# A change to a kernel

A Trainium2 kernel in raw Bass. Each change is traced through the code before it is run; then its result is given, and at the end why.

## The inputs

From the reference program:

~~~python
D_MODEL = 2048
BATCH = 1
SEQ = 256
DEPTH = 2
CHUNK = 64
N_MIXERS = 2
N_A = (DEPTH + N_MIXERS - 1) // N_MIXERS
N_B = DEPTH // N_MIXERS
NORM_EPS = 1e-6
SGU_BLOCK = 128
SGU_WIDTH = 2 * D_MODEL
SGU_GROUPS = 16
SGU_GROUP_DIM = SGU_WIDTH // SGU_GROUPS
MLA_HEADS = 16
Q_LORA_RANK = 448
KV_LORA_RANK = 512
QK_NOPE_DIM = 128
QK_ROPE_DIM = 64
V_HEAD_DIM = 128
MLA_WIDTH = MLA_HEADS * V_HEAD_DIM
ROPE_THETA = 10000.0
Q_BLOCK = 128
DEPTH_2 = 1
HG_HEADS = 8
HG_KDIM = 128
HG_VDIM = 128
HG_QF = HG_HEADS * HG_KDIM
HG_WIDTH = HG_HEADS * HG_VDIM
HG_CHUNK = 64
AT_HEADS = 16
AT_KV_HEADS = 2
AT_HEAD_DIM = 64
AT_GROUP = AT_HEADS // AT_KV_HEADS
AT_WIDTH = AT_HEADS * AT_HEAD_DIM
AT_KV_WIDTH = AT_KV_HEADS * AT_HEAD_DIM
WINDOW = 128
BLOCK = 128
D_FF = 4 * D_MODEL
EPS = 1e-6
SPLIT_SIZES = (HG_QF, HG_QF, HG_WIDTH, HG_WIDTH, AT_WIDTH, AT_KV_WIDTH, AT_KV_WIDTH, D_MODEL, D_MODEL)
D_IN = sum(SPLIT_SIZES)
_drawn_inputs = setup_inputs
def setup_inputs(seed=0):
    out = dict(first_inputs(seed))
    for name, value in second_inputs(seed + 1).items():
        if name != "x":
            out[name + "_2"] = value
    return out
def setup_inputs(seed=0):
    import zlib
    import numpy as np
    out = dict(_drawn_inputs(seed))
    spreads = {}
    factors = {'ada_b': 2.765,
     'sgu_norm_g': 5.411,
     'sgu_b_s': 4.506,
     'mla_q_norm_g': 7.779,
     'mla_kv_norm_g': 3.465,
     'q_norm_2': 3.831,
     'k_norm_2': 5.216,
     'sinks_2': 27.317}
    for name, (base, spread) in spreads.items():
        noise = np.random.default_rng([zlib.crc32(name.encode()), seed]).standard_normal(out[name].shape)
        drawn = base * np.exp(spread * noise) if base else spread * noise
        out[name] = __import__('jax').numpy.asarray(drawn.astype(out[name].dtype))
    for name, factor in factors.items():
        out[name] = (out[name] * factor).astype(out[name].dtype)
    return out
~~~

## The kernel

This version passes the check below. Parts that the changes do not touch are left out, as marked.

~~~python
from collections import namedtuple
from contextlib import ExitStack, contextmanager
import concourse.bass as bass
import numpy as np
from concourse import mybir
ALU = mybir.AluOpType
ACT = mybir.ActivationFunctionType
F32 = mybir.dt.float32
F32R = mybir.dt.float32r
BF16 = mybir.dt.bfloat16
U32 = mybir.dt.uint32
AX = mybir.AxisListType.X
P = 128
T = 2
S = 256
D = 2048
KT = D // P
W2 = 4096
NB = 512
EPS = 1e-6
# ... lines 21 to 28 left out
C_ID, C_TRI, C_ROPE, C_MASK, C_DIST, C_SLOPE, C_SIN, C_EVEN, C_END = 0, 128, 256, 512, 896, 1280, 1296, 1552, 1554
A_C, A_PRE, A_POST, A_MIX, A_FFN, A_KVG, A_ROWS = 0, 16, 48, 80, 96, 112, 116
B_ADA, B_BS, B_QG, B_ROWS = 0, 96, 112, 116
def constants():
# ... lines 33 to 53 left out
    def __init__(self, base=0):
        self.base, self.each, self.turn = base, 0, None
# ... lines 56 to 61 left out
        self.raw, self.chunk, self.acc, self.stg, self.tg, self.ada, self.nrm, self.dv, self.ac, self.po, self.head, self.swa, self.hg, self.sq, self.kept, self.bsq, self.sums, self.read, self.parts = self.by.values()
# ... lines 63 to 72 left out
        c.turn, c.base = None, start[k] + n_turns * c.each
# ... lines 74 to 143 left out
OPENING_SLABS = opening_slabs()
# ... lines 145 to 164 left out
TURN_AFTER = (6, 10, 14, 17)
Place = namedtuple("Place", "slot landed half part frees pair item")
def ffn_plan():
# ... lines 168 to 171 left out
    for kind, c, b in FFN_UNITS:
        chunks, slabs = (BLOCK_CHUNKS, BLOCK_SLABS) if kind == "last" else (PAIR_CHUNKS, PAIR_SLABS)
        names = [s if s in "ab" else f"{s}{k // 2}" for s, k in chunks]
        last = {s: max(i for i, name in enumerate(names) if name == s) for s in slabs}
# ... lines 176 to 183 left out
        for i, ((s, k), name) in enumerate(zip(chunks, names)):
# ... lines 185 to 200 left out
def build(nc, d, out):
    ctx = ExitStack()
    with ctx:
        def sb(name, shape, dt=F32):
            return ctx.enter_context(nc.sbuf_tensor(name, shape, dt))
        def sem(name):
            return ctx.enter_context(nc.semaphore(name))
        cst = sb("cst", [P, C_END])
        va, vb = sb("va", [P, A_ROWS]), sb("vb", [P, B_ROWS])
        mod = sb("mod", [P, 2, 48])
        cond = sb("cond", [P, KT])
        hscale = sb("hscale", [P, KT])
        gpost = sb("gpost", [P, KT])
        gate_t = sb("gate_t", [KT, P])
        gate_out = nc.dram_tensor("gate_out", (2, KT, P), F32, kind="Internal").ap()
# ... lines 216 to 220 left out
        ss, var, sd, rstd = (sb(k, [P, T]) for k in ("ss", "var", "sd", "rstd"))
        bss = sb("bss", [P, T, 4])
        xss = sb("xss", [P, T, 4])
        early = sb("early", [P, 1])
# ... lines 225 to 227 left out
        a_hi = ctx.enter_context(nc.sbuf_tensor("a_hi", [P, KT, S], F32R, align_bytes=2 * CW))
        a_lo = ctx.enter_context(nc.sbuf_tensor("a_lo", [P, KT, S], F32R, align_bytes=2 * CW))
        hi = ctx.enter_context(nc.sbuf_tensor("hi", [P, CHUNKS, CW], F32R, align_bytes=2 * CW))
        lo = ctx.enter_context(nc.sbuf_tensor("lo", [P, CHUNKS, CW], F32R, align_bytes=2 * CW))
        x = sb("x", [P, T, D])
        v = sb("v", [P, T, W2])
        with nc.sbuf_tensor("y", [P, T, D], F32) as y:
# ... lines 235 to 239 left out
        tf = sb("tf", [P, 2, NB])
        acc, acc_s, acc_b = sb("acc", [P, NB]), sb("acc_s", [P, NB]), sb("acc_b", [P, NB])
        with nc.sbuf_tensor("ws", [P, 16, P], F32) as ws, nc.sbuf_tensor("wt", [P, 16, P], F32) as wt, \
                nc.sbuf_tensor("gain", [P, W2], F32) as gain:
            xt = gain[:, :].rearrange("p (k s) -> p k s", k=KT)
        with ExitStack() as over:
# ... lines 246 to 260 left out
            nrm = ov("nrm", [P, 3, T, 18])
            w_nm, w_sum, w_es, w_rec = (ov(k, [P, 2, T]) for k in ("w_nm", "w_sum", "w_es", "w_rec"))
            h_n = ov("h_n", [P, 3, T])
        b_hi = ctx.enter_context(nc.sbuf_tensor("b_hi", [P, KT, S], F32R, align_bytes=2 * CW))
        b_lo = ctx.enter_context(nc.sbuf_tensor("b_lo", [P, KT, S], F32R, align_bytes=2 * CW))
        h_q, h_f, kdup = h_qf[:, 0, :, :], h_qf[:, 1, :, :], h_qf
        oml, lb = tf[:, :, :].rearrange("p a b -> p (a b)"), stage[:, :, :].rearrange("p a b -> p (a b)")
        h_d = acc[:, :].rearrange("p (a b) -> p a b", a=2)
        grow = v[:, 0, 0:D]
        block_junk = tf[:, :, :].rearrange("p a b -> p (a b)").bitcast(BF16)
# ... lines 271 to 273 left out
        turned_x = tf[:, :, :].rearrange("p a (b e s) -> p (a b) e s", b=2, e=2)
# ... lines 275 to 280 left out
        m_t2, m_kr_odd = tf[:, 0, 0:S], tf[:, 1, 0:S]
        sums = cst[:, C_ROPE:C_SLOPE].rearrange("p (k s) -> p k s", k=4)
        first_kept, shared = acc_b[:, :], tf[:, 1, :]
        shared_12, shared_22 = acc[:, :], acc_s[:, :]
        ident = cst[:, C_ID:C_ID + P]
        tri = cst[:, C_TRI:C_TRI + P]
        ps = ctx.enter_context(nc.psum_tensor("ps", [P, 8, NB], F32))
        landed = [sem(f"raw_landed{k}") for k in range(RAWS)]
# ... lines 289 to 294 stand in the diff
        acc_turned, ada_parted, quarters_ready = sem("acc_turned"), sem("ada_parted"), sem("quarters_ready")
        t_turned, t_kept, t_hi, t_lo = (sem(k) for k in ("t_turned", "t_kept", "t_hi", "t_lo"))
        n_ss, n_var, n_sd, n_rstd, n_out = (sem(k) for k in ("n_ss", "n_var", "n_sd", "n_rstd", "n_out"))
        v_ready, ln_done, sp_turned, sp_kept, sp_mixed, vm_act, vm_vec = (sem(k) for k in ("v_ready", "ln_done", "sp_turned", "sp_kept", "sp_mixed", "vm_act", "vm_vec"))
        gain_cols, gate_turned, x_updated = sem("gain_cols"), sem("gate_turned"), sem("x_updated")
        dv_step, po_step = sem("dv_step"), sem("po_step")
        c_ready, kr_kept = sem("c_ready"), sem("kr_kept")
        m_qn_kept, m_kn_kept, m_v_kept, m_roped, m_scored, m_maxed, m_exped, m_turned, m_ptk, m_pv, m_rcp, m_out = (
            sem(k) for k in ("m_qn_kept", "m_kn_kept", "m_v_kept", "m_roped", "m_scored", "m_maxed", "m_exped", "m_turned", "m_ptk", "m_pv", "m_rcp", "m_out"))
        y_ready = sem("y_ready")
        q_cur, w_scored, w_maxed, w_exped, w_scaled, w_turned, w_ptk, w_pv, w_out = (
            sem(k) for k in ("q_cur", "w_scored", "w_maxed", "w_exped", "w_scaled", "w_turned", "w_ptk", "w_pv", "w_out"))
        h_in, h_fg, h_log, h_turned, h_cumk, h_diff, h_exp, h_prod, h_amm, h_am, h_ktk, h_upd, h_st, h_om, h_sq, h_v1, h_sd1, h_done = (
            sem(f"h_{k}") for k in ("in", "fg", "log", "turned", "cumk", "diff", "exp", "prod", "amm", "am", "ktk", "upd", "st", "om", "sq", "v1", "sd1", "done"))
        q_ss, q_sd, q_normed, q_turned, q_kept = (sem(k) for k in ("q_ss", "q_sd", "q_normed", "q_turned", "q_kept"))
        stored, ws_landed, ln_scaled = sem("stored"), sem("ws_landed"), sem("ln_scaled")
        vu_done = sem("vu_done")
        block_sq, gate_kept, y_gated = sem("block_sq"), sem("gate_kept"), sem("y_gated")
        gate_written, gate_landed = sem("gate_written"), sem("gate_landed")
        half_done, x_done = sem("half_done"), sem("x_done")
        xt_kept, rounded, scales, centred = sem("xt_kept"), sem("rounded"), sem("scales"), sem("centred")
        lb_diff, lb_exp, h_gn, h_kf = (sem(k) for k in ("lb_diff", "lb_exp", "h_gn", "h_kf"))
        wt_zero, h_a_zero = sem("wt_zero"), sem("h_a_zero")
        lb_ready = sem("lb_ready")
        w_mixed, x_mixed, x_mixed_hi, x_mixed_lo, p1_kept, up_relu = (
            sem(k) for k in ("w_mixed", "x_mixed", "x_mixed_hi", "x_mixed_lo", "p1_kept", "up_relu"))
# ... lines 321 to 326 left out
        def load(sp, n, *parts):
# ... lines 328 to 330 left out
            for place, source, adds in parts:
                sp.dma_start(place(raw[:, k, :]), source).then_inc(landed[k], adds)
# ... lines 333 to 335 left out
        def sp_block(sp, n, w, col, k0=0, slabs=4, ada=None, half=0):
# ... lines 337 to 340 left out
        def sp_pairs(sp, n, w, col, n_turns, k0=0, slabs=4, ada=None):
            for i in range(n_turns):
                for b in range(2):
                    a = None if ada is None else (ada[0], i * NB + ada[1])
                    sp_block(sp, n, w, i * (2 * NB) + (col + b * NB), k0, slabs, a, b)
        @block.sync
# ... lines 347 to 356 stand in the diff
                (ra[A_FFN:A_FFN + 16], d["norm_ffn_2"].rearrange("a (r q) -> (a r) q", q=P)),
                (ra[A_KVG:A_KVG + 4], d["mla_kv_norm_g"].rearrange("a (r q) -> (a r) q", q=P)),
                (rb[B_ADA:B_ADA + 96], d["ada_b"].rearrange("a (r q) -> (a r) q", q=P)),
# ... lines 360 to 371 stand in the diff
                        rows_w = w.rearrange("(k p) n -> p k n", p=P)[:, 2 * c0.group:2 * c0.group + 4, bass.ds(first_col(c0.block), NB)]
                        load(sp, n, (whole(), rows_w, LAND))
                    else:
                        load(sp, n, *((lambda s, e=e: whole()(s)[:, 2 * e:2 * e + 2, :], kslab(w, c.group, first_col(c.block), NB, 2), LAND // 2)
                                      for e, c in enumerate((c0, c1))))
                elif slab[0] == "a":
                    load(sp, n, *((lambda s, e=e: whole()(s)[:, :, e * S:(e + 1) * S], kslab(ada0, slab[2], e * D + slab[1] * S, S), LAND // 2)
                                  for e in range(2)))
                else:
                    load(sp, n, (whole(), kslab(ada0, slab[1], 8 * NB), LAND))
            wo = d["sgu_w_out"][0]
            for j, (m, col, k0) in enumerate(((w, 2 * W2, 0), (w, D, 0), (w, 2 * W2 + D, 0), (wo, 0, 0), (wo, 0, 4))):
# ... lines 384 to 425 left out
            for r in range(len(chunks) // 2):
                parts = [p for e in range(2) for p in head_parts(*chunks[2 * r + e], e)]
                adds = [LAND - 16 * (len(parts) - 1)] + [16] * (len(parts) - 1)
                load(sp, n, *((place, source, add) for (place, source), add in zip(parts, adds)))
# ... lines 430 to 438 left out
            for half in range(2):
                for i in range(4):
# ... lines 441 to 444 left out
                    sp_block(sp, n, w, i * NB + (5376 + half * D))
# ... lines 446 to 449 left out
            for slot, free, kind, c, b, s in FFN_LOADS:
                slab_read(sp, free - RAWS - 1)
                if kind == "last":
                    to, source = whole(), kslab(w_down, 4 * c + int(s[1]), b * NB)
                else:
                    w, k0, col = (w_up, 0, c * D + b * 2 * NB) if kind == "up" else (w_out2 if kind == "out" else w_down, 4 * c, b * 2 * NB)
                    if s in "ab":
                        to, source = whole(2, 2 * NB), kslab(w, 2 * k0 + "ab".index(s), col, 2 * NB, 2)
                    else:
                        to, source = whole(), kslab(w, k0 + 1 + int(s[1]), col + (s[0] == "q") * NB)
                sp.dma_start(to(raw[:, slot, :]), source).then_inc(landed[slot], LAND)
# ... lines 461 to 464 left out
            for t, at in ((0, slice(D - NB, D)), (1, slice(D - NB, D - NB // 2))):
# ... lines 466 to 500 left out
        def act_result(act, n, dst, func=ACT.Copy, aset=None, width=NB, normed=False):
            act.wait_ge(chunk_used, n.chunk.at(CHUNKS))
            if normed:
                act.wait_ge(n_rstd, n.nrm.base)
            for t in range(T):
# ... lines 506 to 509 left out
                nc.scalar.activation(to, ps[:, 2 * s + t, 0:width], func, scale=rstd[:, t:t + 1] if normed else 1.0).then_inc(acc_free, 1)
# ... lines 511 to 568 left out
        def act_squares(act, n, src, ready=None):
            for t in range(T):
# ... lines 571 to 573 left out
                if n.sq.base or t:
                    act.wait_ge(n_ss, n.sq.base + t)
                nc.scalar.activation(junk[:, 0:one.shape[-1]], one, ACT.Square, accum_out=ss[:, t:t + 1]).then_inc(n_ss, 1)
            n.sq.base += 2
        def act_root(act, n):
            act.wait_ge(n_var, n.nrm.base + 1)
            if n.nrm.base:
                act.wait_ge(n_rstd, n.nrm.base)
            nc.scalar.activation(sd[:, :], var[:, :], ACT.Sqrt).then_inc(n_sd, 1)
            n.nrm.base += 1
        def act_split(act, n, groups, dst, w=P, scale=None, modulated=False, fresh=False, bank=4):
            for g in range(groups):
                if modulated:
                    n.kept.base += 1
                    act.wait_ge(t_kept, n.kept.base)
                    source = tf[0:w, n.tg.base % 2, :]
                else:
                    act.wait_ge(t_turned, n.tg.base + 1)
                    source = ps[0:w, bank + n.tg.base % 2, :]
# ... lines 593 to 601 left out
        def act_tile_root(act, n, t):
            act.wait_ge(n_var, n.nrm.base + 1)
            act.wait_ge(n_rstd, n.nrm.base)
            nc.scalar.activation(sd[:, t:t + 1], var[:, t:t + 1], ACT.Sqrt).then_inc(n_sd, 1)
            n.nrm.base += 1
        def act_tile_square(act, n, t, s):
            act.wait_ge(block_sq, n.bsq.at(1))
            act.wait_ge(n_ss, n.sq.base)
            nc.scalar.activation(tile_junk[:, 0:NB], ps[:, 2 * s + t, :], ACT.Square, accum_out=bss[:, t, 3:4]).then_inc(block_sq, 1)
            n.bsq.base += 1
        def act_x_square(act, n, t, b, updated):
            act.wait_ge(x_updated, updated)
            act.wait_ge(n_ss, n.sq.base - b % 2)
            nc.scalar.activation(tile_junk[:, b % 2 * NB:(b % 2 + 1) * NB], x[:, t, b * NB:(b + 1) * NB], ACT.Square, accum_out=xss[:, t, b:b + 1]).then_inc(n_ss, 1)
# ... lines 616 to 636 left out
        def act_mixed_pair(act, n, up=None, between=None, late=None):
            place = FFN_PLACES[n.chunk.base]
            first = n.chunk.base
            def relu(t, second):
                one = v[:, t, up + second * NB:up + (second + 1) * NB]
                nc.scalar.activation(one, one, ACT.Relu, scale=rstd[:, t:t + 1]).then_inc(up_relu, 1)
            for s in range(PAIR):
# ... lines 644 to 651 left out
                if up is not None and s in (13, 14):
                    act.wait_ge(acc_free, n.acc.at(s - 8))
                    act.wait_ge(n_rstd, n.nrm.base)
# ... lines 655 to 669 left out
        def _(act):
# ... lines 671 to 673 left out
            act.wait_ge(vec_kept, 1)
            nc.scalar.activation(cond[:, :], va[:, A_C:A_C + KT], ACT.Silu).then_inc(cond_ready, 1)
# ... lines 676 to 678 left out
            act.wait_ge(n_rstd, n.nrm.base)
# ... lines 680 to 695 left out
            def scaled(k):
# ... lines 697 to 699 left out
                for t in range(T):
                    piece = v[:, t, g * NB:(g + 1) * NB]
                    nc.scalar.activation(piece, piece, ACT.Identity, bias=nmr[:, t:t + 1], scale=rstd[:, t:t + 1]).then_inc(ln_scaled, 1)
# ... lines 703 to 929 left out
            def head_roots(k):
                h0, h1 = QK_HEADS[k]
                act.wait_ge(q_ss, k + 1)
                nc.scalar.activation(nrm[:, 1, :, h0:h1], nrm[:, 0, :, h0:h1], ACT.Sqrt).then_inc(q_sd, 1)
# ... lines 934 to 999 left out
            def attended(g):
                source = y[:, (g - 4) // 2, 1024 + g % 2 * NB:1024 + (g % 2 + 1) * NB]
                act.wait_ge(w_out, 1 + 8)
                nc.scalar.activation(b_hi[:, 2 * g:2 * g + 2, :], source.rearrange("p (k s) -> p k s", k=2), ACT.Copy).then_inc(t_hi, 1)
# ... lines 1004 to 1038 left out
            for c in range(4):
                for p in range(2):
                    between = {s: (lambda g=4 * p + i: hidden(a_hi, g)) for i, s in enumerate(TURN_AFTER)} if c else                         {} if p else {3: lambda: gained(6), 5: x_rooted}
# ... lines 1042 to 1047 left out
            for p in range(2):
                between = {s: (lambda g=4 * p + i: hidden(b_hi, g)) for i, s in enumerate(TURN_AFTER)}
# ... lines 1050 to 1098 left out
        def ada_sum(dve, n, a, out=acc, chains=(ps[:, 6, :], acc_b[:, :]), between=None):
            k = n.raw.base % RAWS
            here = LAND * (n.raw.base // RAWS + 1)
            if n.raw.turn is not None:
                here = n.raw.turn * (LAND // RAWS * n.raw.each) + here
            dve.wait_ge(landed[k], here)
            for j in range(4):
                if j == 2 and between:
                    between()
                w, c = raw[:, k, j * NB:(j + 1) * NB], cond[:, 4 * a + j:4 * a + j + 1]
                to = chains[j % 2]
                if a or j >= 2:
                    dve.wait_ge(ada_read, n.read.at(-1))
                    ins = nc.vector.scalar_tensor_tensor(out=out[:, :] if a == j == 3 else to, in0=w, scalar=c, in1=to, op0=ALU.mult, op1=ALU.add)
                else:
                    if n.sums.base:
                        dve.wait_ge(ada_acc, n.sums.at())
                    ins = nc.vector.tensor_scalar(to, w, c, None, ALU.mult)
                ins.then_inc(ada_read, 1)
                n.read.base += 1
            if a == 3:
                dve.wait_ge(ada_read, n.read.at())
                nc.vector.tensor_tensor(out[:, :], chains[0], out[:, :], ALU.add).then_inc(ada_acc, 1)
                n.sums.base += 1
            n.raw.base += 1
        def ada_keep(dve, n, layer, col, bank=7, at=0):
# ... lines 1125 to 1150 left out
        def dve_root(dve, n, width):
            nc.vector.tensor_scalar(var[:, :], ss[:, :], 1.0 / width, EPS, ALU.mult, ALU.add).then_inc(n_var, 1)
            dve.wait_ge(n_sd, n.nrm.base + 1)
            nc.vector.reciprocal(rstd[:, :], sd[:, :]).then_inc(n_rstd, 1)
            n.nrm.base += 1
            dve.wait_ge(n_rstd, n.nrm.base)
        def dve_norm(dve, n, width):
            n.sq.base += 2
            dve.wait_ge(n_ss, n.sq.base)
# ... lines 1160 to 1210 left out
        def norm_x(dve, n):
            dve_norm(dve, n, D)
            for t in range(T):
                nc.vector.tensor_scalar(y[:, t, :], x[:, t, :], rstd[:, t:t + 1], None, ALU.mult).then_inc(n_out, 1)
# ... lines 1215 to 1224 left out
        def layer_in(dve, n, layer):
            then(dve, n, nc.vector.scalar_tensor_tensor(
                out=hscale[:, :], in0=mod[:, layer, 16:32], scalar=1.0, in1=va[:, A_PRE + 16 * layer:A_PRE + 16 * layer + 16],
                op0=ALU.add, op1=ALU.mult))
            dve_split_modulated(dve, n, 8, a_hi, a_lo, scale=lambda k: hscale[:, k:k + 1], shift=lambda k: mod[:, layer, k:k + 1])
        def layer_out(dve, n, layer):
            blocks_norm(dve, n)
            for t in range(T):
                dve.wait_ge(y_gated, 8 * layer + 5 + t)
                nc.vector.scalar_tensor_tensor(out=x[:, t, :], in0=y[:, t, :], scalar=rstd[:, t:t + 1], in1=x[:, t, :],
                                               op0=ALU.mult, op1=ALU.add).then_inc(x_updated, 1)
        def dve_tile_ss(dve, n, t, squares):
            then(dve, n, nc.vector.tensor_reduce(ss[:, t:t + 1], squares[:, t:t + 1, :], AX, ALU.add))
            nc.vector.tensor_scalar(var[:, t:t + 1], ss[:, t:t + 1], 1.0 / D, EPS, ALU.mult, ALU.add).then_inc(n_var, 1)
        def dve_tile_rstd(dve, n, t):
            dve.wait_ge(n_sd, n.nrm.base + 1)
            nc.vector.reciprocal(rstd[:, t:t + 1], sd[:, t:t + 1]).then_inc(n_rstd, 1)
            n.nrm.base += 1
            dve.wait_ge(n_rstd, n.nrm.base)
        def dve_tile_gated(dve, layer, t, s, frees):
            last = slice(D - NB, D)
            dve.wait_ge(gate_landed, 16 * (layer + 1))
            nc.vector.tensor_tensor(y[:, t, last], ps[:, 2 * s + t, :], grow[:, last], ALU.mult).then_inc(acc_free, frees)
        def dve_x_update(dve, t, b):
            at = slice(b * NB, (b + 1) * NB)
            nc.vector.scalar_tensor_tensor(out=x[:, t, at], in0=y[:, t, at], scalar=rstd[:, t:t + 1], in1=x[:, t, at],
                                           op0=ALU.mult, op1=ALU.add).then_inc(x_updated, 1)
        def dve_x_normal(dve, t, b):
            at = slice(b * NB, (b + 1) * NB)
            nc.vector.tensor_scalar(y[:, t, at], x[:, t, at], rstd[:, t:t + 1], None, ALU.mult).then_inc(n_out, 1)
# ... lines 1255 to 1262 left out
        def dve_pair(dve, n, i, t, p, layer):
            dve.wait_ge(t_hi, n.tg.base + 1)
            to = slice(t * P, (t + 1) * P)
            if layer is None:
                for e in range(2):
                    k = 2 * p + e
                    ins = nc.vector.scalar_tensor_tensor(out=a_lo[:, k, to], in0=ps[:, 4 + i % 4, e * P:(e + 1) * P],
                                                         scalar=va[:, A_MIX + k:A_MIX + k + 1], in1=a_hi[:, k, to].bitcast(F32),
# ... lines 1271 to 1276 left out
        def dve_mixed_pair(dve, n, up=None, between=None):
# ... lines 1278 to 1285 left out
            for s in range(PAIR):
# ... lines 1287 to 1302 left out
                if between and s in between:
                    between[s]()
# ... lines 1305 to 1319 left out
        def keep_gate(dve, layer):
            dve.wait_ge(gate_turned, layer + 1)
            nc.vector.tensor_copy(gate_t[:, :], ps[0:KT, 6 + layer, 0:P]).then_inc(gate_kept, 1)
        def gate_cols(dve, n, layer):
            nc.vector.tensor_tensor(gpost[:, :], mod[:, layer, 32:48], va[:, A_POST + 16 * layer:A_POST + 16 * layer + 16],
                                    ALU.mult).then_inc(gain_cols, 1)
        @block.vector
# ... lines 1327 to 1345 stand in the diff
                k2 = slice(2 * g, 2 * g + 2)
                dve.wait_ge(ada_summed, n.ada.at(1))
                nc.vector.tensor_tensor(shift_scale(mod[:, 0, :], 0, g), ps[:, 7, 0:4].rearrange("p (a c) -> p a c", a=2),
                                        shift_scale(vb, B_ADA, g), ALU.add).then_inc(ada_kept, 1)
                n.ada.base += 1
                dve.wait_ge(ada_kept, 1 + n.ada.base)
                nc.vector.scalar_tensor_tensor(out=hscale[:, k2], in0=mod[:, 0, 16 + 2 * g:18 + 2 * g], scalar=1.0,
                                               in1=va[:, A_PRE + 2 * g:A_PRE + 2 * g + 2], op0=ALU.add, op1=ALU.mult).then_inc(scales, 1)
            def split(g):
                n.kept.base += 1
                dve.wait_ge(t_hi, g + 1)
                nc.vector.tensor_tensor(a_lo[:, 2 * g:2 * g + 2, :], tf[:, g % 2, :].rearrange("p (k s) -> p k s", k=2),
# ... lines 1358 to 1368 left out
            def end_of_block(j):
# ... lines 1370 to 1373 left out
                if j == 9:
# ... lines 1375 to 1378 left out
                    nc.vector.tensor_scalar(var[:, :], agg[:, :].rearrange("p (t k) -> p t k", k=2)[:, :, 1], 1.0, EPS, ALU.mult, ALU.add).then_inc(n_var, 1)
                if j == 10:
                    dve.wait_ge(n_sd, n.nrm.base + 1)
                    nc.vector.reciprocal(rstd[:, :], sd[:, :]).then_inc(n_rstd, 1)
                    n.nrm.base += 1
                    dve.wait_ge(n_rstd, n.nrm.base)
                    nc.vector.scalar_tensor_tensor(out=nmr[:, :], in0=agg[:, :].rearrange("p (t k) -> p t k", k=2)[:, :, 0], scalar=-1.0,
                                                   in1=rstd[:, :], op0=ALU.mult, op1=ALU.mult).then_inc(centred, 1)
            ready = {c + 3 - (c == 4): g for c, g in GROUP_AFTER.items()}
            last_ends = {q: c.block for q, c in enumerate(OPENING) if c.ends and c.turn >= 3 * PHASE_W}
            turned_at = {c + 5: k for k, c in enumerate(SPATIAL_AFTER)}
# ... lines 1390 to 1399 left out
            for slab in OPENING_SLABS[4:]:
                if slab[0] == "w":
                    w = slab[1]
# ... lines 1403 to 1406 left out
                else:
                    out_ = acc if slab[0] == "s" else (acc, acc_s)[slab[1] % 2]
                    ada_sum(dve, n, slab[-1], out_, early, between=(lambda: split(0)) if slab == ("a", 1, 0) else None)
# ... lines 1410 to 1413 left out
            def biased(g):
                dve.wait_ge(sp_mixed, 2 * SPATIAL.index(g) + 2)
                for e in range(2):
                    gg = 2 * g + e
                    ins = nc.vector.tensor_scalar(v[:, 1, gg * S:(gg + 1) * S], ps[:, 5, e * S:(e + 1) * S],
                                                  vb[:, B_BS + gg:B_BS + gg + 1], None, ALU.add)
# ... lines 1420 to 1429 left out
            def u_steps(k):
                for _ in range(k):
                    lo_next(dve, n)
                    c = n.chunk.base - 2 * U_FIRST
                    if c % 8 in (0, 2, 4):
                        ada_sum(dve, n, (c // 8 * 3 + c % 8 // 2) % 4)
# ... lines 1436 to 1447 left out
            then(dve, n, nc.vector.tensor_tensor(mod[:, 0, 32:48], mod[:, 0, 32:48], vb[:, B_ADA + 32:B_ADA + 48], ALU.add))
# ... lines 1449 to 1458 left out
            for k in range(5):
                lo_next(dve, n)
                if k in (0, 2):
                    ada_sum(dve, n, 2 + k // 2)
# ... lines 1463 to 1465 left out
            then(dve, n, nc.vector.tensor_tensor(mod[:, 1, 0:32], mod[:, 1, 0:32], vb[:, B_ADA + 48:B_ADA + 80], ALU.add))
            nc.vector.scalar_tensor_tensor(out=hscale[:, :], in0=mod[:, 1, 16:32], scalar=1.0, in1=va[:, A_PRE + 16:A_PRE + 32],
# ... lines 1468 to 1479 left out
            n.sq.base += 4
            dve.wait_ge(n_ss, n.sq.base)
# ... lines 1482 to 1506 left out
            n.sq.base += 4
            dve.wait_ge(n_ss, n.sq.base)
# ... lines 1509 to 1518 left out
            cq = [v[:, t, D:D + 448] for t in range(T)]
            ckv = [v[:, t, D + 448:D + 960] for t in range(T)]
# ... lines 1521 to 1523 left out
            for t in range(T):
                nc.vector.tensor_scalar(ckv[t], ckv[t], rstd[:, t:t + 1], None, ALU.mult).then_inc(c_ready, 1)
            dve_steps(dve, n, 6)
            dve_split(dve, n, 2, b_hi[:, 4:8, :], b_lo[:, 4:8, :], scale=lambda k: va[:, A_KVG + k:A_KVG + k + 1])
# ... lines 1528 to 1531 left out
            for t in range(T):
                nc.vector.tensor_scalar(cq[t], cq[t], rstd[:, t:t + 1], None, ALU.mult).then_inc(c_ready, 1)
            dve_steps(dve, n, 1)
            def rotate(bank, c0, to, signal):
                first, second, sin = slice(0, 64), slice(64, P), slice(C_SIN, C_SIN + S)
                nc.vector.tensor_tensor(m_t, ps[:, bank, c0:c0 + S], cst[:, C_ROPE:C_ROPE + S], ALU.mult)
                nc.vector.tensor_tensor(m_t2[first], ps[second, bank, c0:c0 + S], cst[second, sin], ALU.mult)
                then(dve, n, nc.vector.tensor_tensor(m_t2[second], ps[first, bank, c0:c0 + S], cst[first, sin], ALU.mult))
                nc.vector.tensor_tensor(to, m_t, m_t2, ALU.add).then_inc(signal, 1)
            def keys_rotated():
                rotate(6, 0, m_kr, kr_kept)
                dve.wait_ge(kr_kept, 1)
                nc.vector.tensor_scalar(m_kr_odd, m_kr, cst[:, C_EVEN + 1:C_EVEN + 2], None, ALU.mult).then_inc(kr_kept, 1)
                nc.vector.tensor_scalar(m_kr, m_kr, cst[:, C_EVEN:C_EVEN + 1], None, ALU.mult).then_inc(kr_kept, 1)
            def masked(h):
                dve.wait_ge(m_scored, h + 1)
                then(dve, n, nc.vector.scalar_tensor_tensor(out=m_s, in0=ps[:, 6, 0:384], scalar=MLA_SCALE,
                     in1=cst[:, C_MASK:C_MASK + 384], op0=ALU.mult, op1=ALU.add))
# ... lines 1550 to 1552 left out
            def turned(h):
                dve.wait_ge(m_exped, 2 * (h + 1))
                nc.vector.reciprocal(m_rec, m_sum).then_inc(m_rcp, 1)
                dve.wait_ge(m_turned, h + 1)
                nc.vector.tensor_copy(m_pt, ps[:, 7, 0:384]).then_inc(m_ptk, 1)
            def ada_due():
                done = n.chunk.base + AHEAD - HEADS_C
# ... lines 1560 to 1565 stand in the diff
            dve_steps(dve, n, 1)
            ada_due()
            dve_split(dve, n, 2, b_hi, b_lo, 112, scale=lambda k: vb[0:112, B_QG + k:B_QG + k + 1])
            for k in range(4):
                dve_steps(dve, n, 1)
                if k == 2:
# ... lines 1572 to 1618 left out
            then(dve, n, nc.vector.tensor_tensor(mod[:, 1, 32:48], mod[:, 1, 32:48], vb[:, B_ADA + 80:B_ADA + 96], ALU.add))
# ... lines 1620 to 1633 left out
            for k in range(4):
                piece = slice(k * S, (k + 1) * S)
                then(dve, n, nc.vector.reciprocal(lb[:, piece], oml[:, piece]))
# ... lines 1637 to 1656 left out
            n.sq.base += 4
            dve.wait_ge(n_ss, n.sq.base)
# ... lines 1659 to 1678 left out
            n.sq.base += 4
            dve.wait_ge(n_ss, n.sq.base)
# ... lines 1681 to 1691 left out
            def head_squares(k, evicted=None):
                h0, h1 = QK_HEADS[k]
                dve.wait_ge(acc_free, n.acc.base + 4 if evicted is None else evicted)
                sq = v[:, :, W2 - NB:W2 - NB + 64 * (h1 - h0)]
# ... lines 1696 to 1699 left out
                nc.vector.tensor_scalar(nrm[:, 0, :, h0:h1], nrm[:, 0, :, h0:h1], 1.0 / 64, EPS, ALU.mult, ALU.add).then_inc(q_ss, 1)
# ... lines 1701 to 1744 left out
            def mixed_turn(half, i, first=False, last=False):
# ... lines 1746 to 1802 left out
                nc.vector.tensor_scalar(h_n[:, 0, :], h_n[:, 0, :], 1.0 / P, EPS, ALU.mult, ALU.add).then_inc(h_v1, 1)
                dve.wait_ge(h_sd1, n.hg.at(1))
                then(dve, n, nc.vector.reciprocal(h_n[:, 2, :], h_n[:, 1, :]))
# ... lines 1806 to 1825 left out
            def attended(g):
                source = y[:, (g - 4) // 2, 1024 + g % 2 * NB:1024 + (g % 2 + 1) * NB]
                dve.wait_ge(t_hi, n.tg.base + 1)
                nc.vector.tensor_tensor(b_lo[:, 2 * g:2 * g + 2, :], source.rearrange("p (k s) -> p k s", k=2),
# ... lines 1830 to 1832 left out
            gained = lambda g: dve_split(dve, n, 1, b_hi[:, 2 * g:2 * g + 2, :], b_lo[:, 2 * g:2 * g + 2, :],
                                         scale=lambda k: va[:, A_FFN + 2 * g + k:A_FFN + 2 * g + k + 1])
# ... lines 1835 to 1859 left out
            turning = lambda to, p: {s: (lambda g=4 * p + i: hidden(to, g)) for i, s in enumerate(TURN_AFTER)}
            for c in range(4):
                for p in range(2):
                    between = turning((a_hi, a_lo), p) if c else {} if p else {3: lambda: gained(6), 5: x_normed}
                    if c:
                        between[15] = (lambda: dve_sums_lo(dve, c + 2, 1)) if p else lambda: dve_sums(dve, n, (a_hi, a_lo))
                    dve_mixed_pair(dve, n, c % 2 * D + p * 2 * NB, between)
# ... lines 1867 to 1869 left out
            for p in range(2):
                between = turning((b_hi, b_lo), p)
                between[15] = (lambda: dve_sums_lo(dve, 6, 0)) if p else lambda: dve_sums(dve, n, (b_hi, b_lo))
                dve_mixed_pair(dve, n, None, between)
# ... lines 1874 to 1877 left out
            for t, c0, c1 in ((0, 0, NB), (1, 0, NB // 2), (1, NB // 2, NB)):
# ... lines 1879 to 1882 left out
                at = slice(D - NB + c0, D - NB + c1)
# ... lines 1884 to 1898 left out
        def _(pool):
# ... lines 1900 to 1908 left out
            nc.gpsimd.memset(tf[:, :, :], 0.0).then_inc(set_up, 1)
            nc.gpsimd.memset(ones[:, :], 1.0).then_inc(set_up, 1)
            pool.wait_ge(set_up, 2)
            nc.gpsimd.memset(wt[64:128, :, 0:64], 0.0).then_inc(wt_zero, 1)
            pool.wait_ge(wt_zero, 1)
            def gained(k):
                g = SPATIAL[k]
                for t in range(T):
# ... lines 1917 to 1923 stand in the diff
                pool.wait_ge(quarters_ready, k - 1)
                tt(quarter, quarter, ident[:, 32 * k:32 * k + 32], ALU.add).then_inc(quarters_ready, 1)
            pool.wait_ge(quarters_ready, 3)
            for k in (1, 2, 3):
                ins = nc.gpsimd.tensor_copy(quarters[:, 32 * k:32 * k + 32], quarter)
# ... lines 1929 to 1950 left out
            for k in range(2):
                pool_pairs(pool, n, 2, lambda t, at: tt(v[:, t, at(D)], v[:, t, at(D)], stage[:, t, :], ALU.mult))
# ... lines 1953 to 1972 left out
            for g in range(4):
                pool.wait_ge(acc_free, n.acc.at(6))
                pool.wait_ge(m_out, 2 + 8 * (g + 1))
                for t in range(T):
                    o = v[:, t, D + g * NB:D + (g + 1) * NB]
# ... lines 1978 to 2008 left out
            for b in range(4):
                c, e = slice(b * NB, (b + 1) * NB), slice(D + b * NB, D + (b + 1) * NB)
# ... lines 2011 to 2017 left out
            for c in range(5):
                if c < 4:
                    for b in range(4):
                        for t in range(T):
                            pool.wait_ge(up_relu, 8 * c + 2 * b + t + 1)
                            one = v[:, t, c % 2 * D + b * NB:c % 2 * D + (b + 1) * NB]
# ... lines 2024 to 2075 left out
        def pe_mixed_pair(pe, n, x2, x_set, k, between=None):
# ... lines 2077 to 2080 left out
            def then_between(s):
                if between and s in between:
                    between[s]()
# ... lines 2084 to 2118 left out
        def pe_ada(pe, n, acc=acc, bank=7, at=0, summed=None):
# ... lines 2120 to 2144 left out
        def pe_group(pe, n, src, g, sem, count, bank=4):
            pe.wait_ge(sem, count)
# ... lines 2147 to 2167 left out
        def pe_tile_chunk(pe, n, x2, s, k0, kts, width, t, ahead, begins, ends):
# ... lines 2169 to 2173 left out
            for j, w in enumerate(parts):
# ... lines 2175 to 2177 left out
            for j, w in enumerate(parts):
                ins = nc.tensor.matmul(out_, x2[0][:, k0 + j, rows_], lo[:, c, w], start=False, stop=ends and j == kts - 1)
            return ins
        def pe_by_tiles(pe, n, x2, s, places, kts=2, width=NB, begins=False, ends=False, tells=False, before=None):
            for t in range(T):
                for c, k0 in enumerate(places):
# ... lines 2184 to 2200 left out
        def pe_gate_turned(pe, layer):
# ... lines 2202 to 2204 left out
            nc.tensor.transpose(ps[0:KT, 6 + layer, 0:P], gpost[:, :], ident).then_inc(gate_turned, 1)
        def cols(buf, k0=0):
            return lambda t, k: buf[:, t, k0 + k * P:k0 + (k + 1) * P]
        @block.tensor
        def _(pe):
# ... lines 2210 to 2219 stand in the diff
                for k in range(2 * g, 2 * g + 2):
                    for t in range(T):
                        ins = nc.tensor.transpose(ps[:, XT_BANKS[g], k % 2 * S + t * P:k % 2 * S + (t + 1) * P], y[:, t, k * P:(k + 1) * P], ident)
                ins.then_inc(t_turned, 1)
            def unread(bank, k):
# ... lines 2225 to 2236 left out
            for q, (m, j, h, begins, ends) in enumerate(OPENING):
# ... lines 2238 to 2280 left out
            pe_blocks_turning(pe, n, B, cols(v, D), PARTIAL + 16, stays=True)
# ... lines 2282 to 2325 left out
            pe_block(pe, n, A, width=448, extra={5: lambda: latent(2, cols(v, D + 448))})
# ... lines 2327 to 2389 left out
            heads_y = lambda g, bank=0: pe_group(pe, n, cols(v, D), g, y_ready, 2 * (g // 2 + 1), bank)
            keys(0)
            latent(4, lambda t, k: v[:, t, D + 112 * k:D + 112 * (k + 1)], 112)
# ... lines 2393 to 2451 left out
                        for t in range(T):
                            a = y[:, t, (2 * g - 2 + e) * P:(2 * g - 1 + e) * P] if g else kdup[:, t, e, :]
                            ins = nc.tensor.transpose(ps[:, 4 + (g if g < 3 else 2 + g % 2), e * S + t * P:e * S + (t + 1) * P], a, ident)
                    ins.then_inc(q_turned, 1)
            pe_block(pe, n, A)
# ... lines 2457 to 2462 stand in the diff
                        ins = nc.tensor.transpose(ps[:, 4 + g % 4, e * S + t * P:e * S + (t + 1) * P], src(t, 2 * (g % 4) + e), ident)
                ins.then_inc(t_turned, 1)
                n.tg.base += 1
            def all_heads_turned():
                pe.wait_ge(h_done, 1 + 8)
                for g in range(4):
                    turned_head(g, cols(y))
            def mixed_turn(half, last=False):
# ... lines 2471 to 2484 left out
                def w_values():
                    pe.wait_ge(w_ptk, n.swa.at(1))
                    pe.wait_ge(w_out, n.swa.at(1))
                    for k, (c0, t, begins, ends) in enumerate(((0, 0, True, True), (P, 0, True, False), (P, 1, False, True))):
# ... lines 2489 to 2561 left out
            ffn = lambda c: lambda t, k: v[:, t, c % 2 * D + k * P:c % 2 * D + (k + 1) * P]
# ... lines 2563 to 2570 left out
            turning = lambda c, ready, p: {s: (lambda g=4 * p + i: hidden(c, ready, g)) for i, s in enumerate(TURN_AFTER)}
            for c, ready in enumerate((0, 8, 24)):
# ... lines 2573 to 2604 left out
~~~

## The check

Each version is built for the chip and then run in the instruction-level simulator with its race detector on. The run must end, and the outputs must be finite and agree with the reference within bounds. A version can fail by a data race, a semaphore race, a deadlock, NaN or inf, wrong values, a read of memory that it has not written, or a refusal by the build. The simulator fills memory that was never written with NaN and refuses most reads of bytes that still belong to an earlier tile. The race detector takes semaphore waits and drains, with what follows from them, as order. Queue order serves between TensorE's matmuls and transposes, except in the row-tile case below; on another engine it does not order a compute instruction's write after an earlier compute instruction's read, whatever the distance. It also counts as data races, when nothing orders them, two engines on one PSUM bank and 32-partition quadrant, reads included; two matmuls from different row tiles of one tiling mode into one bank and quadrant; and two Pool instructions in which different Q7 cores both read or both write the same 16 partitions, the cores being counted from each operand's start partition. A wait on an engine's compute instruction covers its earlier compute instructions. Most reads of SBUF or PSUM bytes last written under another tensor's name are refused, padding included.

## Change 1, to the kernel above

~~~diff
--- before.py
+++ after.py
@@ -289,6 +289,7 @@
         hi_ready, lo_ready, chunk_used = (sem(k) for k in ("hi_ready", "lo_ready", "chunk_used"))
         acc_free, stage_free = sem("acc_free"), sem("stage_free")
         small_landed, x_landed, gain_landed, rows_landed = (sem(k) for k in ("small_landed", "x_landed", "gain_landed", "rows_landed"))
+        first_landed, constants_landed = sem("first_landed"), sem("constants_landed")
         set_up = sem("set_up")
         vec_turned, vec_kept, cond_ready = sem("vec_turned"), sem("vec_kept"), sem("cond_ready")
         ada_read, ada_acc, ada_summed, ada_kept = sem("ada_read"), sem("ada_acc"), sem("ada_summed"), sem("ada_kept")
@@ -347,10 +348,10 @@
         def _(sp):
             n = Counts()
             sp.wait_ge(set_up, 2)
-            sp.dma_start(cst[:, :], d["constants"]).then_inc(small_landed, 16)
             ra, rb = tf[:, 0, 0:P], tf[:, 0, P:2 * P]
+            sp.dma_start(ra[A_C:A_C + 16], d["c"].rearrange("a (r q) -> (a r) q", q=P)).then_inc(first_landed, 16)
+            sp.dma_start(cst[:, 0:P], d["constants"][:, 0:P]).then_inc(first_landed, 16)
             small = [
-                (ra[A_C:A_C + 16], d["c"].rearrange("a (r q) -> (a r) q", q=P)),
                 (ra[A_PRE:A_PRE + 32], d["pre_g"].rearrange("a (r q) -> (a r) q", q=P)),
                 (ra[A_POST:A_POST + 32], d["post_g"].rearrange("a (r q) -> (a r) q", q=P)),
                 (ra[A_MIX:A_MIX + 16], d["norm_mix_2"].rearrange("a (r q) -> (a r) q", q=P)),
@@ -360,12 +361,15 @@
                 (rb[B_BS:B_BS + 16], d["sgu_b_s"].rearrange("a g t -> (a g) t")),
                 (rb[B_QG:B_QG + 4, 0:112], d["mla_q_norm_g"].rearrange("a (r q) -> (a r) q", q=112)),
             ]
-            for place, source in small:
-                sp.dma_start(place, source).then_inc(small_landed, 16)
             w = d["sgu_w_in"][0]
             ada0, ada1 = d["ada_w"][0], d["ada_w"][1]
             first_col = lambda j: W2 + j * NB if j < 8 else (j - 8) * NB
-            for slab in OPENING_SLABS:
+            for r, slab in enumerate(OPENING_SLABS):
+                if r == 1:
+                    for place, source in small:
+                        sp.dma_start(place, source).then_inc(small_landed, 16)
+                if r == len(OPENING_SLABS) // 2:
+                    sp.dma_start(cst[:, P:C_END], d["constants"][:, P:C_END]).then_inc(constants_landed, 16)
                 if slab[0] == "w":
                     c0, c1 = OPENING[2 * slab[1]], OPENING[2 * slab[1] + 1]
                     if c0.block == c1.block:
@@ -1327,19 +1331,23 @@
         def _(dve):
             n = Counts()
             dve.wait_ge(vec_turned, 1)
-            nc.vector.tensor_copy(va[:, :], ps[:, 4, 0:A_ROWS]).then_inc(vec_kept, 1)
-            nc.vector.tensor_copy(vb[:, :], ps[:, 4, P:P + B_ROWS]).then_inc(vec_kept, 1)
+            nc.vector.tensor_copy(va[:, 0:KT], ps[:, 3, 0:KT]).then_inc(vec_kept, 1)
             dve.wait_ge(cond_ready, 1)
             early = (ps[:, 6, :], ps[:, 5, :])
+            def first_var():
+                n.sq.base += 2
+                dve.wait_ge(n_ss, n.sq.base)
+                nc.vector.tensor_scalar(var[:, :], ss[:, :], 1.0 / D, EPS, ALU.mult, ALU.add).then_inc(n_var, 1)
+            def first_rstd():
+                dve.wait_ge(n_sd, n.nrm.base + 1)
+                nc.vector.reciprocal(rstd[:, :], sd[:, :]).then_inc(n_rstd, 1)
+                n.nrm.base += 1
             ada_sum(dve, n, 0, acc, early)
-            n.sq.base += 2
-            dve.wait_ge(n_ss, n.sq.base)
-            nc.vector.tensor_scalar(var[:, :], ss[:, :], 1.0 / D, EPS, ALU.mult, ALU.add).then_inc(n_var, 1)
-            ada_sum(dve, n, 1, acc, early)
-            dve.wait_ge(n_sd, n.nrm.base + 1)
-            nc.vector.reciprocal(rstd[:, :], sd[:, :]).then_inc(n_rstd, 1)
-            n.nrm.base += 1
-            ada_sum(dve, n, 2, acc, early)
+            dve.wait_ge(vec_turned, 2)
+            nc.vector.tensor_copy(va[:, KT:A_ROWS], ps[:, 4, KT:A_ROWS]).then_inc(vec_kept, 1)
+            nc.vector.tensor_copy(vb[:, :], ps[:, 4, P:P + B_ROWS]).then_inc(vec_kept, 1)
+            ada_sum(dve, n, 1, acc, early, between=first_var)
+            ada_sum(dve, n, 2, acc, early, between=first_rstd)
             ada_sum(dve, n, 3, acc, early)
             shift_scale = lambda buf, at, g: buf[:, at:at + 32].rearrange("p (a c) -> p a c", a=2)[:, :, 2 * g:2 * g + 2]
             def modulated(g):
@@ -1560,6 +1568,7 @@
                 if done % 4 == 0:
                     ada_sum(dve, n, done // 4 % 4 - 1 if done % 16 else 3, acc, (acc_s[:, :], acc_b[:, :]))
             dve.wait_ge(chunk_used, n.chunk.base + CHUNKS)
+            dve.wait_ge(constants_landed, 16)
             keys_rotated()
             dve_steps(dve, n, 1)
             ada_due()
@@ -1917,7 +1926,7 @@
                     pool.wait_ge(ln_scaled, 2 * k + t + 1)
                     piece = v[:, t, g * NB:(g + 1) * NB]
                     tt(piece, piece, gain[:, g * NB:(g + 1) * NB], ALU.mult).then_inc(ln_done, 1)
-            pool.wait_ge(small_landed, 160)
+            pool.wait_ge(first_landed, 32)
             quarter = quarters[:, 0:32]
             tt(quarter, ident[:, 0:32], ident[:, 32:64], ALU.add).then_inc(quarters_ready, 1)
             for k in (2, 3):
@@ -2210,10 +2219,12 @@
             n = Counts()
             mm = nc.tensor.matmul
             A, B = (a_hi, a_lo), (b_hi, b_lo)
-            pe.wait_ge(small_landed, 160)
+            pe.wait_ge(first_landed, 32)
+            nc.tensor.transpose(ps[:, 3, 0:16], tf[0:16, 0, 0:P], cst[0:16, C_ID:C_ID + 16]).then_inc(vec_turned, 1)
+            pe.wait_ge(small_landed, 128)
             nc.tensor.transpose(ps[:, 4, 0:A_ROWS], tf[0:A_ROWS, 0, 0:P], cst[0:A_ROWS, C_ID:C_ID + A_ROWS])
             nc.tensor.transpose(ps[:, 4, P:P + B_ROWS], tf[0:B_ROWS, 0, P:2 * P], cst[0:B_ROWS, C_ID:C_ID + B_ROWS]).then_inc(vec_turned, 1)
-            pe.wait_ge(vec_kept, 2)
+            pe.wait_ge(vec_kept, 3)
             def x_turned(g):
                 if g >= 3:
                     pe.wait_ge(xt_kept, g - 2 if g < 5 else g)
@@ -2457,6 +2468,7 @@
             pe_block(pe, n, A, extra={5: lambda: heads_turned(0, 3)})
             pe.wait_ge(q_kept, 3)
             pe.wait_ge(h_a_zero, 1)
+            pe.wait_ge(constants_landed, 16)
             def turned_head(g, src):
                 for e in range(2):
                     for t in range(T):
~~~

### Trace

1. Hunks in order.
   - Two new semaphores, `first_landed` and `constants_landed`.
   - SP: the row load of `c` and `cst[:, 0:P]` go first on `first_landed`. Eight small loads move to just before opening slab 1, on `small_landed`. `cst[:, P:C_END]` moves to half way through the opening slabs, on `constants_landed`.
   - DVE: `va` is copied in two parts, the first from bank 3. `vb` and the rest of `va` are copied after `ada_sum` 0. The var and rstd steps become callbacks inside `ada_sum` 1 and 2.
   - DVE before `keys_rotated()`: wait `constants_landed` 16.
   - Pool: the wait becomes `first_landed` 32.
   - PE: a 16-row transpose into bank 3 is added, the waits change to 32, 128 and `vec_kept` 3, and a `constants_landed` wait is added before `turned_head`.

2. Landing counts. The old group was the constants plus nine rows (c, pre_g, post_g, norm_mix, norm_ffn, kvg, ada_b, b_s, q_norm), ten DMAs, 160. Removing `c` and the constants leaves eight, 8 × 16 = 128, which is what PE waits for. `first_landed` gets two DMAs, 32. `constants_landed` gets one, 16. Each wait asks for the full total, so the partial increments of two DMAs in flight cannot meet it early. The Trainium skill's page on DMA warns about exactly that case, and these waits stay clear of it.

3. Bytes of `tf`. Pool's memset of `tf` precedes all loads through `sp.wait_ge(set_up, 2)`. The first transpose reads `tf[0:16, 0, 0:P]`. Do the late small loads touch that? The `ra` loads begin at row `A_PRE = 16`. The `rb` loads use columns 128 to 255. The regions are disjoint. The rows are complete: A covers 0–15, 16–47, 48–79, 80–95, 96–111, 112–115. B covers 0–95, 96–111, 112–115, the last only 112 columns wide, with the rest zero from the memset.

4. Legality of the new transpose. The input is [16, 128], the identity is `cst[0:16, 0:16]`, the output is [128, 16] in bank 3, all fp32. The identity columns 0..127 are in the first constants DMA. The second transposes use identity columns up to 115, also inside 0..127. All three operands start at partition 0.

5. PSUM banks. DVE reads `ps[:, 3, 0:KT]` after `vec_turned` 1 while PE may write bank 4, a different bank. DVE then runs `ada_sum` 0 in banks 6 and 5 (`early`), again apart from bank 4. DVE reads bank 4 only after `vec_turned` 2, attached to the last PE transpose, which covers the earlier one. PE issues nothing more until `vec_kept` 3, that is all three copies, so later use of banks 3 and 4 is ordered after the reads. The 16-row transpose and the later full-height products in bank 3 are separated by the same wait.

6. `va` and `vb` coverage. The first copy writes 0..15, the second 16..115, and `vb` 0..115. ACT waits `vec_kept` 1 and reads `va[:, A_C:A_C + KT]`, exactly the first copy. DVE's first reads of `vb` and of `va[:, A_PRE...]` are in `modulated`, after `ada_summed`. That is raised by PE, which has passed `vec_kept` 3. The copies are therefore complete.

7. Does the weaker meaning of `vec_kept` 1 hurt ACT? Formerly it implied that the bank-4 transposes had read `tf`. Now ACT can run while `tf` is still being loaded. The visible consumer is Silu into `cond`, harmless. The squares write `junk`, whose definition is in omitted lines. `block_junk` is a `tf` view, but the printed `act_squares` names `junk`, a separate name. The printed lines show no ACT write to `tf` there. This remains a small open risk.

8. `tf` reuse by the split. `split(g)` uses `tf[:, g % 2, :]`, which follows the x transposes. Those are PE instructions issued after `vec_kept` 3, so both vector transposes have read `tf` by then.

9. Callbacks. `between` runs at j == 2. In `ada_sum(..., 1)`, `first_var` raises `n.sq.base` from 0 to 2, waits `n_ss` 2 and writes `var`, adding `n_var` 1. ACT's `act_root` waits `n_var` 1. In `ada_sum(..., 2)`, `first_rstd` waits `n_sd` 1 and adds `n_rstd` 1. The order var, sd, rstd is unchanged. The callbacks do not touch `n.read`, so the step following still waits on `n.read.at(-1)` as counted. Neither touches `acc`, bank 5 or bank 6.

10. Can the start deadlock?
    - PE needs `vec_kept` 3, hence DVE's `ada_sum` 0, hence slab 0 and `cond`.
    - SP issues slab 0 with no earlier slab to wait for, and the small loads come before slab 1.
    - `cond` needs `vec_kept` 1, from `first_landed` and the bank-3 transpose.
    - DVE then waits `vec_turned` 2, from small loads already issued.
    - `first_var` needs ACT's x squares; the x load is not printed, but DVE waited for those squares before too.
    No cycle appears.

11. SP half way. The constants load at `len(OPENING_SLABS) // 2` waits for nothing of its own beyond the preceding slabs. Its consumers come after the opening, so they do not hold up the slabs before it. It writes columns 128 to 1553, disjoint from the identity being read.

12. Readers of the late constants. Rope, sin, even and the mask are read by DVE in `rotate`, `keys_rotated` and `masked`. `keys_rotated()` is the first call, with its wait immediately above. Does the opening use `tri`? The spatial work in view uses `wt_zero` and `ident`, and `quarters` is built from ident columns 0 to 127 only, covered by Pool's `first_landed` 32. PE's turns with `tri` belong to the h part, after the new PE wait. DVE readers of dist and slope follow its own wait in program order. ACT or Pool readers, if any, are in omitted lines; by then they would follow signals from a DVE that has waited.

13. `sums` later overwrites `cst[:, C_ROPE:C_SLOPE]` in the feed-forward part. Both DVE and PE have waited `constants_landed` long before that, so the DMA write is ordered ahead of it.

14. Other waits on the changed counts. A leftover `small_landed` 160 would hang, and a leftover `vec_kept` 2 would be weaker. Both known 160 waits are changed, and none other is printed.

15. Weighing. Counts, bytes, banks and start-up order close. The riskiest new access is the half-way load of `cst[:, P:C_END]` against its first reader, closed by `dve.wait_ge(constants_landed, 16)` before `keys_rotated()` and by the PE wait before the h part. What remains is an unseen early reader, or a `junk` that lies over `tf`. The version is expected to pass.

Verdict before the run: it passes the check (chance of passing: 83 in 100).

### Result

The version passed the check. It also gave the right result on a Trainium2 chip.

## Why change 1 passed

A near version failed with a data race:

~~~text
PsumBankConflict: PSUM bank conflict (core 0): PE WRITE(ps) and the earlier DVE READ(ps) both use PSUM bank 4, partitions 0-31, and nothing orders them: the earlier instruction is DVE instruction #1 and engine PE is only synchronized with DVE instructions through #0.
Prior Instruction I-5533 : DVE TensorCopy wait:S[vec_turned]>=1 out=[dt.float32@va_set:[[116, 128], [1, 16]]] in=[dt.float32@ps_set+2304:[[4096, 128], [1, 16]]]  update:S[vec_kept]++1
[cut]
~~~

From that version to this one:

~~~diff
--- before.py
+++ after.py
@@ -1332,5 +1332,5 @@
             n = Counts()
             dve.wait_ge(vec_turned, 1)
-            nc.vector.tensor_copy(va[:, 0:KT], ps[:, 4, 2 * P:2 * P + KT]).then_inc(vec_kept, 1)
+            nc.vector.tensor_copy(va[:, 0:KT], ps[:, 3, 0:KT]).then_inc(vec_kept, 1)
             dve.wait_ge(cond_ready, 1)
             early = (ps[:, 6, :], ps[:, 5, :])
@@ -2221,5 +2221,5 @@
             A, B = (a_hi, a_lo), (b_hi, b_lo)
             pe.wait_ge(first_landed, 32)
-            nc.tensor.transpose(ps[:, 4, 2 * P:2 * P + 16], tf[0:16, 0, 0:P], cst[0:16, C_ID:C_ID + 16]).then_inc(vec_turned, 1)
+            nc.tensor.transpose(ps[:, 3, 0:16], tf[0:16, 0, 0:P], cst[0:16, C_ID:C_ID + 16]).then_inc(vec_turned, 1)
             pe.wait_ge(small_landed, 128)
             nc.tensor.transpose(ps[:, 4, 0:A_ROWS], tf[0:A_ROWS, 0, 0:P], cst[0:A_ROWS, C_ID:C_ID + A_ROWS])
~~~

The weak place is between PE's first transpose and its next two. After `.then_inc(vec_turned, 1)` on the 16-row transpose, PE waits only for `small_landed` 128, a count that says nothing about DVE. It then writes `ps[:, 4, 0:A_ROWS]` and `ps[:, 4, P:P + B_ROWS]`, while DVE may still be copying the first 16 columns out of PSUM.

In the near version that copy read `ps[:, 4, 2 * P:2 * P + KT]`: other columns, the same bank. The message names the PE write and the DVE TensorCopy that waits for `vec_turned` 1, in bank 4, partitions 0-31, with PE synchronized with DVE only through #0. The rule is in the stated check, and the Trainium skill's PSUM page agrees: two engines on one bank and 32-partition quadrant conflict, even on disjoint columns.

Here the transpose writes `ps[:, 3, 0:16]` and DVE reads `ps[:, 3, 0:KT]`, so the unordered pair uses banks 3 and 4. DVE reads bank 4 only after `dve.wait_ge(vec_turned, 2)`, whose second increment is on the last of these transposes. `pe.wait_ge(vec_kept, 3)` then holds PE's later instructions until all three copies are done.

The trace in hindsight. Step 5 decided it: it separated the bank 3 read from the bank 4 writes and found the waits on `vec_turned` 2 and `vec_kept` 3. The last step ranked the late constants load as riskiest, while the near version's failure was at the banks that step 5 had already closed. Step 7, on where `junk` lies, and step 12, on `tri` and on ACT or Pool readers of the late constants, rested partly on left-out lines. The pass settles both doubts for the simulator: no race was reported. The separate chip run gave the right result.

To carry over. When one PSUM evacuation is split so that an early part can be read sooner, check whether TensorE's next write, which no longer waits for that read, lands in the same bank and quadrant, even at other columns.
